# A change to a kernel

A Trainium2 kernel in raw Bass. Each change is traced through the code before it is run; then its result is given, and at the end why.

## The inputs

From the reference program:

~~~python
D_MODEL = 1024
BATCH = 1
SEQ = 512
DEPTH = 2
HEAD_DIM = 64
A_HEADS = 6
A_PATTERNS = ((128, 1), (512, 4), (2048, 16))
B_HEADS = 6
C_Q_HEADS = 6
C_KV_HEADS = 2
C_GROUP = C_Q_HEADS // C_KV_HEADS
C_WINDOW = 128
N_BRANCHES = 3
A_WIDTH = A_HEADS * HEAD_DIM
B_WIDTH = B_HEADS * HEAD_DIM
C_Q_WIDTH = C_Q_HEADS * HEAD_DIM
C_KV_WIDTH = C_KV_HEADS * HEAD_DIM
IN_SIZES = (A_WIDTH, A_WIDTH, A_WIDTH, B_WIDTH, B_WIDTH, B_WIDTH, B_HEADS,
            C_Q_WIDTH, C_KV_WIDTH, C_KV_WIDTH, N_BRANCHES * D_MODEL)
IN_COLS = sum(IN_SIZES)
BLOCK = 128
ROPE_THETA = 10000.0
RMS_EPS = 1e-6
NEG_INF = -1e30
PEER_HEADS = 8
PEER_DK = 256
PEER_DK_HALF = PEER_DK // 2
N_KEYS = 128
N_EXPERTS = N_KEYS * N_KEYS
PEER_TOPK = 16
PEER_CHUNK = 128
kernel_name = "hybrid_dilated_fox_swasink_peer"
_drawn_inputs = setup_inputs
def setup_inputs(seed: int = 0) -> dict:
    key = jax.random.key(seed)
    ks = jax.random.split(key, 18)
    f32 = jnp.float32
    def nrm(k, shape, scale):
        return jax.random.normal(k, shape, f32) * scale
    return {
        "x": nrm(ks[0], (BATCH, SEQ, D_MODEL), 1.0),
        "positions": jnp.broadcast_to(jnp.arange(SEQ, dtype=jnp.int32), (BATCH, SEQ)),
        "norm1_g": 1.0 + nrm(ks[1], (DEPTH, D_MODEL), 0.05),
        "w_in": nrm(ks[2], (DEPTH, D_MODEL, IN_COLS), D_MODEL ** -0.5),
        "b_forget": 2.0 + nrm(ks[3], (DEPTH, B_HEADS), 0.5),
        "sinks": nrm(ks[4], (DEPTH, C_Q_HEADS), 0.5),
        "b_gate": nrm(ks[5], (DEPTH, N_BRANCHES, D_MODEL), 0.1),
        "w_br_a": nrm(ks[6], (DEPTH, A_WIDTH, D_MODEL), A_WIDTH ** -0.5),
        "w_br_b": nrm(ks[7], (DEPTH, B_WIDTH, D_MODEL), B_WIDTH ** -0.5),
        "w_br_c": nrm(ks[8], (DEPTH, C_Q_WIDTH, D_MODEL), C_Q_WIDTH ** -0.5),
        "w_out": nrm(ks[9], (DEPTH, D_MODEL, D_MODEL), D_MODEL ** -0.5),
        "norm2_g": 1.0 + nrm(ks[10], (DEPTH, D_MODEL), 0.05),
        "peer_wq": nrm(ks[11], (DEPTH, D_MODEL, PEER_HEADS * PEER_DK), D_MODEL ** -0.5),
        "peer_k1": nrm(ks[12], (DEPTH, N_KEYS, PEER_DK_HALF), PEER_DK_HALF ** -0.5),
        "peer_k2": nrm(ks[13], (DEPTH, N_KEYS, PEER_DK_HALF), PEER_DK_HALF ** -0.5),
        "peer_u": nrm(ks[14], (DEPTH, N_EXPERTS, D_MODEL), D_MODEL ** -0.5),
        "peer_v": nrm(ks[15], (DEPTH, N_EXPERTS, D_MODEL), PEER_HEADS ** -0.5),
        "final_g": 1.0 + nrm(ks[16], (D_MODEL,), 0.05),
    }
def setup_inputs(seed=0):
    import zlib
    import numpy as np
    out = dict(_drawn_inputs(seed))
    spreads = {}
    factors = {'sinks': 5.131}
    for name, (base, spread) in spreads.items():
        noise = np.random.default_rng([zlib.crc32(name.encode()), seed]).standard_normal(out[name].shape)
        drawn = base * np.exp(spread * noise) if base else spread * noise
        out[name] = __import__('jax').numpy.asarray(drawn.astype(out[name].dtype))
    for name, factor in factors.items():
        out[name] = (out[name] * factor).astype(out[name].dtype)
    return out
~~~

## The kernel

This version passes the check below. Parts that the changes do not touch are left out, as marked.

~~~python
from contextlib import ExitStack
import numpy as np
import concourse.bass as bass
from concourse import mybir
ALU = mybir.AluOpType
ACT = mybir.ActivationFunctionType
F32 = mybir.dt.float32
F32R = mybir.dt.float32r
I32 = mybir.dt.int32
U32 = mybir.dt.uint32
AX = mybir.AxisListType
P = 128
T, D = 512, 1024
NT, NK = T // P, D // P
DH = 64
HEADS = 6
HP = HEADS // 2
TOPK = 16
PH = 8
RMS_EPS = 1e-6
# ... lines 21 to 42 left out
F_REPS = DH // F_COLS
F_HALF = F_REPS * F_COLS
F_ROWS = DH + F_HALF
STEPS = [(0, (0, 1)), (0, (2,)), (0, (3,)), (2, (0, 1)), (2, (2, 3)), (1, (0, 1)), (1, (2,)), (1, (3,))]
NW = len(STEPS)
NU = 2 * NT * BRANCHES
NG = BRANCHES
FIRST_OF, LAST_OF = (0, 3, 5), (2, 4, 7)
DEN_LINKS = sum(3 if br == 2 else 1 for br, _ in STEPS)
PROJ_BANK = 4
TURN_BANK, O_BANK, GATE_BANK = 2, 3, 4
OUT_BANK = (2, 3, 0, 1), (4, 5, 6, 7)
PRE_SLOTS = 2
SLOTS = PRE_SLOTS + 2 * NW
PROJ_GROUPS, PROJ_FIRST = PROJ_CHUNKS * NT * NK // 2, 5
EARLY_GROUPS, EARLY_FIRST, EARLY_LAST = EARLY * NK, 5, 5
SPLIT_HI_AT, SPLIT_LO_AT = {0: 0, 2: 1, 5: 2, 7: 3}, {1: 0, 3: 1, 6: 2, NW: 3}
BRANCH_COLS, MERGE_COLS = 2 * HP * P, (NK + HP) * P
LAST_HI_AT = {0: (0, 0, CW // 2), 1: (0, CW // 2, CW), 5: (1, 0, BRANCH_COLS)}
LAST_LO_AT = {2: (0, 0, CW // 2), 3: (0, CW // 2, CW), 6: (1, 0, BRANCH_COLS)}
# ... lines 63 to 68 stand in the diff
NEAR, FAR = 4, 4
CANDS = NEAR * TOPK + (TOPK - NEAR) * FAR
NDT = NT - 1
TD = NDT * P
ROWED = NT - 1
E = 32
TU = TD - E
KQ = P // E
E_TILE, E_ROWS = NDT - 1, slice(P - E, P)
G_RING, G_PER_STEP, G_TOK = 4, 3, 4
GROUPS = TU // G_TOK
G_STEPS = -(-GROUPS // G_PER_STEP)
G_SHORT = G_STEPS * G_PER_STEP - GROUPS
J_G = FIND_STEPS // 2
J_TAIL = J_G + G_STEPS // 2
SLICE = 32
SLICES = TU // SLICE
PER_SLICE = SLICE // G_TOK
V_LOADS, I_PER_LOAD = 16, 8
V_CHUNKS = C_V // V_LOADS
# ... lines 89 to 118 left out
        self.sem, self.n = sem, 0
# ... lines 120 to 124 left out
    def __init__(self, eng, sem, before, per, passed=None):
        self.eng, self.sem, self.before, self.per, self.n = eng, sem, before, per, 0
# ... lines 127 to 170 left out
def build(nc, a, out):
    DEPTH = a["bgate"].shape[1]
    act_d = nc.dram_tensor("act_d", (C_U, P, 2 * TU), F32, kind="Internal").ap()
    gate_d = nc.dram_tensor("gate_d", (SLICES, P, P * SLICE), F32, kind="Internal").ap()
    with ExitStack() as ctx:
        def sb(name, shape, dt=F32, to=ctx):
            return to.enter_context(nc.sbuf_tensor(name, shape, dt))
        def sem(name):
            return ctx.enter_context(nc.semaphore(name))
        ps = [ctx.enter_context(nc.psum_tensor(f"bank{i}", [P, T], F32)) for i in range(8)]
        h = sb("h", [P, NT, D])
        xT_hi, xT_lo = sb("xT_hi", [P, NK, T], F32R), sb("xT_lo", [P, NK, T], F32R)
        raw = [sb(f"raw{s}", [P, CW]) for s in range(2)]
        hi = [sb(f"hi{s}", [P, CW], F32R) for s in range(2)]
        lo = [sb(f"lo{s}", [P, CW], F32R) for s in range(2)]
        ident, iota = sb("ident_sb", [P, P]), sb("iota_sb", [P, P])
        spread = sb("spread_sb", [P, P])
        mask = {0: sb("mask_a", [P, T]), 1: sb("mask_b", [P, T]), 2: sb("mask_c", [P, 2 * P])}
        select = sb("select_sb", [P, 2 * P], F32R)
        keysT = sb("keysT", [P, DEPTH, 2, P])
        norm_g = sb("norm_g", [P, 2 * DEPTH, NK])
        final_g = raw[1][:, 0:D]
        bgate = sb("bgate_sb", [P, DEPTH, 3 * NK])
        bforget = sb("bforget_sb", [F_ROWS, DEPTH + 1])
        sink = sb("sink_sb", [P, DEPTH * HEADS])
        cos, sin = sb("cos", [P, NT, 32]), sb("sin", [P, NT, 32])
        pos_i, pos_f = sb("pos_i", [P, NT], I32), sb("pos_f", [P, NT])
        small = sb("small", [P, 3])
        eps, one, zero = (small[:, i:i + 1] for i in range(3))
# ... lines 200 to 205 stand in the diff
        oT_hi = sb("oT_hi", [P, HP * BRANCHES, T], F32R, mixer)
        oT_lo = sb("oT_lo", [P, HP * BRANCHES, T], F32R, mixer)
        heads = ExitStack()
        proj = sb("proj", [P, NT, F_COLS + PROJ_PARTS * PROJ_COLS], to=heads)
        to_pair = sb("to_pair", [P, 16], to=heads)
        v_ab = sb("v_ab", [P, NT, 2 * P], to=heads)
        kv = sb("kv", [P, NT, 4, 2, DH], to=heads)
        qT = {br: sb(f"qT{br}", [P, T], to=heads) for br in range(3)}
        kT = {br: sb(f"kT{br}", [P, T], to=heads) for br in range(3)}
        cum = sb("cum", [F_ROWS, T], F32R, heads)
        fg = sb("fg", [F_ROWS, 2, T], to=heads)
        lg = sb("lg", [P, LG_RING, 2, T], to=heads)
        f_cols = lg[:, 0, 0, 0:NT * F_HALF].rearrange("p (t c) -> p t c", t=NT)
        turned = sb("turned", [P, 2, NT // 2 * 6 * 32], to=heads)
        heads.close()
        merge = ExitStack()
        mg_hi, mg_lo = sb("mg_hi", [P, NK, T], F32R, merge), sb("mg_lo", [P, NK, T], F32R, merge)
        gates = sb("gates", [P, 2, T], to=merge)
        acc, part = sb("acc", [P, T], to=merge), sb("part", [P, T], to=merge)
        xs = sb("xs", [P, NT, D], to=merge)
# ... lines 226 to 233 left out
        x_row = sb("x_row", [P, D])
# ... lines 235 to 239 left out
        qhT = sb("qhT", [P, 2, 2, T], to=find)
# ... lines 241 to 254 left out
        rows = sb("rows", [P, NR + 1, D], to=table)
        x_e = y_e = rows[:, NR]
        scores = rows[:].rearrange("p r d -> p (r d)").rearrange("p (h b t n) -> p h b t n", h=PH, b=2, t=NT)
        slot_f, found_i = rows[:, 0], rows[:, 1].bitcast(U32)
        chosen = [rows[:, 2], rows[:, 3]]
        table.close()
        weigh = ExitStack()
        gate_in = sb("gate_in", [P, 2, SLICES, I_PER_LOAD, SLICE], to=weigh)
        w_lo, w_hi = sb("w_lo", [P, 2, 2, TU], F32R, weigh), sb("w_hi", [P, 2, 2, TU], F32R, weigh)
        act_in = sb("act_in", [P, 2, 2, TU], to=weigh)
        act_k = sb("act_k", [P, 2, 2, TU], to=weigh)
        yT = gate_in[:, 0].rearrange("p q i t -> p (q i t)").rearrange("p (k t) -> p k t", k=NK)
        weigh.close()
        first_in, ident_in, consts_in = sem("first_in"), sem("ident_in"), sem("consts_in")
        x_in = [sem(f"x_in{t}") for t in range(NT)]
        dve_passed, pool_passed, sp_passed, act_passed = (
            sem(n) for n in ("dve_passed", "pool_passed", "sp_passed", "act_passed"))
        raw_in = [sem(f"raw_in{s}") for s in range(2)]
        hi_done, lo_done, w_used = sem("hi_done"), sem("lo_done"), sem("w_used")
        hi0_done, lo0_done = sem("hi0_done"), sem("lo0_done")
        tables_link, tables_ready, angle_ready = sem("tables_link"), sem("tables_ready"), sem("angle_ready")
# ... lines 276 to 281 stand in the diff
            sem(n) for n in ("proj_ps", "proj_ev", "rope_link", "heads_ps", "heads_act", "heads_dve"))
        f_copied, f_ps, f_x, f_act, f_link, cum_hi, cum_lo = (
            sem(n) for n in ("f_copied", "f_ps", "f_x", "f_act", "f_link", "cum_hi", "cum_lo"))
        s_ps, mx_link, lg_done, ex_done, den_link, pn_done, tr_done, pt_done, pv_done, o_hi, o_lo = (
            sem(n) for n in ("s_ps", "mx_link", "lg_done", "ex_done", "den_link", "pn_done", "tr_done",
                             "pt_done", "pv_done", "o_hi", "o_lo"))
        gate_ps, br_ps, sig_done, gated, acc_link, mg_hi_done, mg_lo_done, out_ps = (
            sem(n) for n in ("gate_ps", "br_ps", "sig_done", "gated", "acc_link", "mg_hi_done", "mg_lo_done", "out_ps"))
        q_ev, sc_ps, sc_ev = sem("q_ev"), sem("sc_ps"), sem("sc_ev")
        topk_link, look_link, shift_ready, exp_ready, idx_done, g_done, idx_ps, idx_ev = (
            sem(n) for n in ("topk_link", "look_link", "shift_ready", "exp_ready", "idx_done", "g_done", "idx_ps", "idx_ev"))
        u0_ps, gelu0, gelu1 = sem("u0_ps"), sem("gelu0"), sem("gelu1")
        norm_in, x_row_done, ids_done, row_done = (sem(n) for n in ("norm_in", "x_row_done", "ids_done", "row_done"))
        row_gelu, row_weighed = sem("row_gelu"), sem("row_weighed")
        norm_e_in, e_link, e_gelu, e_weighed = (
            sem(n) for n in ("norm_e_in", "e_link", "e_gelu", "e_weighed"))
        v_ps, yT_act, yT_dve = sem("v_ps"), sem("yT_act"), sem("yT_dve")
        oh_act_link, oh_act_done = sem("oh_act_link"), sem("oh_act_done")
        rows_in = [sem(f"rows_in{r}") for r in range(NR)]
        act_out = [sem(f"act_out{s}") for s in range(2)]
        oh_done, g_ps, g_ev = sem("oh_done"), sem("g_ps"), sem("g_ev")
# ... lines 303 to 310 left out
        ident_loads = [(ident, a["ident"]), (norm_g, a["norm_g"])]
# ... lines 312 to 319 left out
        def _(sp):
# ... lines 321 to 375 left out
            for i, tt in enumerate(X_TILES[0]):
                sp.wait_ge(out_ready, i + 1)
                sp.dma_start(out[tt], xs[:, tt]).then_inc(stored, 16)
            sp.wait_ge(stored, 16 * NT)
        @block.gpsimd
        def _(pool):
# ... lines 382 to 387 left out
            for l in range(DEPTH):
# ... lines 389 to 397 left out
                def split_lo(p, s):
                    pool.wait_ge(hi_done, 2 * p + s + 1)
                    pool.tensor_tensor(lo[s][:], raw[s][:], hi[s][:].bitcast(F32), ALU.subtract).then_inc(lo_done, 1)
# ... lines 401 to 407 left out
                for c in HALVED:
                    s = c % 2
                    for i in range(2):
# ... lines 411 to 415 left out
                        pool.tensor_tensor(lo[s][:, half], raw[s][:, half], hi[s][:, half].bitcast(F32),
                                           ALU.subtract).then_inc(lo_done if i else lo0_done, 1)
# ... lines 418 to 427 left out
        def _(act):
            def split_hi(p, s, n=CW):
                act.wait_ge(raw_in[s], 16 * p + 16)
                act.wait_ge(w_used, 2 * p + s + 1)
                act.activation(hi[s][:, 0:n], raw[s][:, 0:n], ACT.Copy).then_inc(hi_done, 1)
            def ahead(p, s, n=CW):
                split_hi(p + s, 1 - s, n)
            def tile(tt):
                return slice(tt * P, tt * P + P)
            for dst, src in ident_loads:
                act.dma_start(dst[:], src).then_inc(ident_in, 16)
            act.sem_inc(q_ev, CR)
            act.sem_inc(sc_ev, CR)
            act.sem_inc(gelu0, 1)
            act.sem_inc(idx_ev, 1)
            act.sem_inc(gelu1, 1)
            act.sem_inc(g_ev, G_RING)
            for s in range(2):
                act.sem_inc(act_out[s], 16 * (KEPT // 2))
            def squares(q, first=0, end=NT):
                if first == 0:
                    act.activation(rms[:, 0:1], eps[:], ACT.Sqrt)
                link = Chain(act, square_link, 2 * NT * q + 2 * first, 2 * (end - first))
# ... lines 451 to 464 stand in the diff
                    act.wait_ge(eps_ready, 1)
                    squares(0)
                    split_hi(lp, 0, KVW)
                    act.wait_ge(ident_in, 16 * len(ident_loads))
                x_split_hi(2 * l)
                for s in range(KV_CHUNKS):
                    ahead(lp, s, CW if s else KVW)
                if l == 0:
                    act.wait_ge(first_in, 16 * len(first_loads))
                    act.activation(select[:], select_in[:], ACT.Copy)
                    act.wait_ge(angle_ready, 1)
                    act.activation(sin[:], sin[:], ACT.Sin)
                    act.activation(cos[:], cos[:], ACT.Sin).then_inc(tables_ready, 1)
                act.wait_ge(w_used, 2 * lp + KV_CHUNKS + CR)
                for tt in range(NT):
                    for copy in range(2):
                        last = act.activation(kv[:, tt, :, copy],
                                              ps[tt][:, 0:KV_COLS].rearrange("p (m d) -> p m d", m=4), ACT.Copy)
                last.then_inc(kv_ev, 1)
                def proj_evict(b, r, tt, with_f=False):
# ... lines 485 to 491 left out
                    act.activation(proj[:, tt, to], ps[PROJ_BANK + tt][:, 0:to.stop - to.start], ACT.Copy).then_inc(proj_ev, 1)
                for c in range(PROJ_CHUNKS):
                    p, s = lp + KV_CHUNKS // 2 + c // 2, c % 2
                    ahead(p, s)
                    if c == 3:
                        link = Chain(act, f_act, 2 * l, 2)
                        act.wait_ge(f_x, l + 1)
                        link(act.activation(fg[:, 1], fg[:, 1], ACT.Exp))
                        link(act.activation(fg[:, 1], fg[:, 1], ACT.Ln, bias=one[0:F_ROWS, 0:1]))
                        link.end()
                    if s == 1:
                        for tt in range(NT):
                            if c == 3 and tt == NT - 1:
                                act.wait_ge(f_link, 4 * l + 4)
                                act.activation(cum[:], fg[:, 1], ACT.Copy).then_inc(cum_hi, 1)
                            proj_evict(l * HP, c // 2, tt, True)
                act.wait_ge(consts_in, CONSTS)
                def attention(hp, last):
                    b = l * HP + hp
                    for x in (1, 3, 5):
                        act.wait_ge(heads_ps, 6 * b + x + 1)
                        act.activation(kT[TRANSPOSED[x][1]][:], ps[HB[x]][:], ACT.Copy).then_inc(heads_act, 1)
                    for w in range(NW + 1):
                        if w < NW:
                            act.wait_ge(lg_done, NW * b + w + 1)
                            for x, _, bl, first in parts(w):
                                for hh in range(2):
                                    u = units(w).start + 2 * x + hh
                                    weights = lg[:, w % LG_RING, hh, first * P:(first + len(bl)) * P]
                                    done = act.activation(weights, weights, ACT.Exp, bias=nmx[:, u:u + 1], accum_out=den[:, u:u + 1])
# ... lines 522 to 525 left out
                        for hh in range(2 if w > 0 else 0):
# ... lines 527 to 529 left out
                            act.activation(lg[:, v % LG_RING, hh, 0:nk], ps[TURN_BANK][:, 0:nk], ACT.Copy).then_inc(pt_done, 1)
# ... lines 531 to 542 left out
                def tasks(hp, w, last):
                    if last and w in LAST_HI_AT:
# ... lines 545 to 549 left out
                        done = act.activation(hi[s][:, part], raw[s][:, part], ACT.Copy)
# ... lines 551 to 555 left out
                def o_hi_split(b, hp, g):
                    act.wait_ge(pv_done, NW * b + LAST_OF[g] + 2)
                    act.activation(oT_hi[:, bass.ds(hp * 3 + STEPS[LAST_OF[g]][0], 1), :].rearrange("p o t -> p (o t)"),
                                   ps[O_BANK][:], ACT.Copy).then_inc(o_hi, 1)
# ... lines 560 to 562 left out
                for M in range(C_MRG):
# ... lines 564 to 571 left out
                    act.activation(gates[:, M % 2], ps[GATE_BANK + M % 4][:], ACT.Sigmoid,
                                   bias=bgate[:, l, M:M + 1]).then_inc(sig_done, 1)
# ... lines 574 to 576 left out
                    if br == 2:
                        act.wait_ge(acc_link, 2 * (l * NK + cb) + 2)
                        act.activation(mg_hi[:, cb], acc[:], ACT.Copy).then_inc(mg_hi_done, 1)
# ... lines 580 to 583 left out
                def q_evac(n, s):
                    act.wait_ge(w_used, 2 * (lp + P_WQ) + n + 1 + CR)
                    act.wait_ge(sc_ps, l * PH + n + 1)
                    for half in range(2):
                        last = act.activation(qhT[:, s, half], ps[2 * s + half][:], ACT.Copy)
                    last.then_inc(q_ev, 1)
                def s_evac(n, s):
                    act.wait_ge(sc_ps, l * PH + n + 1 + CR)
                    for half in range(2):
                        last = act.activation(scores[:, n, half], ps[4 + 2 * s + half][:].rearrange("p (a n) -> p a n", a=NT), ACT.Copy)
# ... lines 594 to 606 left out
                def gelu(j, s, which, kept=False):
                    k, dst = l * C_U + 2 * j + s, act_k if kept else act_s
                    if which == 0:
# ... lines 610 to 612 left out
                        elif not (isinstance(j, int) and j == l == 0):
# ... lines 614 to 623 left out
                def hi_half(c, i):
# ... lines 625 to 630 left out
                    act.activation(hi[s][:, half], raw[s][:, half], ACT.Copy).then_inc(hi_done if i else hi0_done, 1)
                for st in range(FIND_STEPS):
# ... lines 633 to 642 left out
                    for tt in IDX_AT.get(st, ()):
                        act.wait_ge(idx_ps, l * NDT + tt + 2)
                        act.activation(idx1T[:, tile(tt)], ps[2 + tt][:, 0:P], ACT.Copy)
                        act.activation(idx2T[:, tile(tt)], ps[2 + tt][:, P:2 * P], ACT.Copy)
                        act.activation(gT[:, tile(tt)], ps[2 + tt][:, 2 * P:3 * P], ACT.Copy).then_inc(idx_ev, 1)
                    store_act(st // 2, st % 2)
                def g_evac(q):
# ... lines 650 to 655 left out
                    act.activation(dst, src, ACT.Copy).then_inc(g_ev, 1)
# ... lines 657 to 659 left out
                def onehots(q, n):
                    slot = q % G_RING
                    act.wait_ge(g_ps, l * GROUPS + q + 1)
                    for r in range(G_TOK):
                        t = q * G_TOK + r
                        last = act.activation(onehot[:, slot, r, 1], iota[:], ACT.Square, scale=-1.0, bias=idx2T[:, t:t + 1])
                    last.then_inc(oh_act_link, 1)
                    act.wait_ge(oh_act_link, n)
                    act.activation(onehot[:, slot, :, 1], onehot[:, slot, :, 1], ACT.Relu, scale=-1.0,
                                   bias=one[:, 0:1]).then_inc(oh_act_done, 1)
# ... lines 670 to 689 left out
                def weights_hi(k, s):
                    act.wait_ge(prod_done, l * C_V + k + 1)
                    act.wait_ge(w_used, 2 * (lp + P_V) + k + 1)
                    act.activation(w_hi[:, s], acts_of(k, s), ACT.Copy).then_inc(w_hi_done, 1)
# ... lines 694 to 723 left out
                for x in range(0, NK, 2):
                    act.wait_ge(v_ps, NK * l + x + 1)
                    act.activation(yT[:, V_BLOCKS[x]], ps[V_BLOCKS[x]][:, 0:TU], ACT.Copy).then_inc(yT_act, 1)
                squares(2 * l + 2, 1)
        @block.vector
        def _(dve):
            def split_lo(p, s, n=CW):
                dve.wait_ge(hi_done, 2 * p + s + 1)
                dve.tensor_tensor(lo[s][:, 0:n], raw[s][:, 0:n], hi[s][:, 0:n].bitcast(F32), ALU.subtract).then_inc(lo_done, 1)
# ... lines 733 to 739 left out
            dve.memset(eps[:], RMS_EPS).then_inc(eps_ready, 1)
            def angles():
                link = Chain(dve, tables_link, 0, 12)
                dve.wait_ge(zeros_ready, 1)
                link(dve.memset(one[:], 1.0))
                dve.wait_ge(first_in, 16 * len(first_loads))
                link(dve.tensor_copy(pos_f[:], pos_i[:]))
                link(dve.tensor_tensor(sin[:], bc(pos_f[:], 2, 32), sin[:], ALU.mult))
                turns = v_ab[:, 0, 0:P].rearrange("p (a b) -> p a b", a=NT)
                link(dve.tensor_scalar(turns, sin[:], 1.0 / TWO_PI, ROUND, ALU.mult, ALU.add))
                link(dve.tensor_scalar(turns, turns, ROUND, None, ALU.subtract))
                for c in PI_PARTS:
                    link(dve.scalar_tensor_tensor(out=sin[:], in0=turns, scalar=-c, in1=sin[:], op0=ALU.mult, op1=ALU.add))
                link(dve.tensor_scalar(sin[:], sin[:], -PI_BELOW, PI_BELOW, ALU.max, ALU.min))
                link(dve.tensor_scalar(turns, sin[:], TWO_PI / 4, -TWO_PI, ALU.is_gt, ALU.mult))
                link(dve.scalar_tensor_tensor(out=cos[:], in0=sin[:], scalar=TWO_PI / 4, in1=turns, op0=ALU.add, op1=ALU.add))
                link(dve.tensor_scalar(cos[:], cos[:], -PI_BELOW, PI_BELOW, ALU.max, ALU.min))
                link.end()
                dve.sem_inc(angle_ready, 1)
            def row_scale(q, i):
                tt = X_TILES[q % 2][i]
                dve.wait_ge(square_link, 2 * NT * q + 2 * i + 2)
                dve.reciprocal(rstd[:, tt:tt + 1], rms[:, tt:tt + 1]).then_inc(rstd_link, 1)
                dve.wait_ge(rstd_link, NT * q + i + 1)
                if q < 2 * DEPTH:
                    dve.tensor_scalar(xs[:, tt], h[:, tt], rstd[:, tt:tt + 1], None, ALU.mult).then_inc(xs_done, 1)
                else:
                    dve.wait_ge(final_in, 16)
# ... lines 768 to 777 stand in the diff
                dve.tensor_tensor(oT_lo[:, o, :].rearrange("p o t -> p (o t)"), ps[O_BANK][:],
                                  oT_hi[:, o, :].rearrange("p o t -> p (o t)").bitcast(F32),
                                  ALU.subtract).then_inc(o_lo, 1)
            found, looked = Count(topk_link), Count(look_link)
            for l in range(DEPTH):
                lp = l * PAIRS
                if l == 0:
                    for i in range(NT):
                        row_scale(0, i)
                    split_lo(lp, 0, KVW)
                x_split_lo(2 * l)
                def rotate(link, rot, n, op):
                    ts = slice(op // 6 * 2, op // 6 * 2 + 2)
                    t1, t2 = rot[:, ts, :, 0], rot[:, ts, :, 1]
                    s_b, c_b = bc(sin[:, ts], 2, n), bc(cos[:, ts], 2, n)
                    t1s, t2s = (turned[:, i, 0:2 * n * 32].rearrange("p (t r d) -> p t r d", t=2, r=n) for i in range(2))
                    dst, a_, b_, how = ((t2s, t2, s_b, ALU.mult), (t1s, t1, s_b, ALU.mult), (t1, t1, c_b, ALU.mult),
                                        (t2, t2, c_b, ALU.mult), (t1, t1, t2s, ALU.subtract), (t2, t2, t1s, ALU.add))[op % 6]
                    link(dve.tensor_tensor(dst, a_, b_, how))
                for s in range(KV_CHUNKS):
                    ahead(lp, s, CW if s else KVW)
# ... lines 799 to 809 left out
                link = Chain(dve, rope_link, 12 * l * HP, 12)
                f_chain = Chain(dve, f_link, 4 * l, 4)
                for c in range(PROJ_CHUNKS):
                    if c == 3:
                        dve.wait_ge(consts_in, CONSTS)
                        if l == 0:
                            dve.tensor_scalar(sink[:], sink[:], -1.0, None, ALU.mult).then_inc(sink_link, 1)
                            dve.wait_ge(sink_link, 1)
                        dve.wait_ge(f_ps, l + 1)
                        f_chain(dve.tensor_scalar(fg[:, 0], ps[F_BANK][0:F_ROWS, :], bforget[:, l:l + 1], None, ALU.add))
                        f_chain(dve.scalar_tensor_tensor(out=fg[:, 1], in0=fg[:, 0], scalar=-1.0, in1=fg[:, 0],
                                                         op0=ALU.mult, op1=ALU.min))
# ... lines 822 to 827 left out
                    for op in range(6 * (c - 2), 6 * (c - 1)) if c >= 2 else ():
                        rotate(link, rot, 6, op)
                link.end()
                dve.wait_ge(f_act, 2 * l + 2)
                f_chain(dve.scalar_tensor_tensor(out=fg[:, 0], in0=fg[:, 0], scalar=0.0, in1=fg[:, 1],
                                                 op0=ALU.min, op1=ALU.subtract))
                f_chain(dve.tensor_tensor_scan(fg[:, 1], fg[:, 0], zero[0:F_ROWS].broadcast_to([F_ROWS, T]), 0.0, ALU.add, ALU.add))
                f_chain.end()
                def attention(hp, last):
# ... lines 837 to 843 left out
                    def maxima(w):
# ... lines 845 to 847 left out
                        for hh in range(2):
                            wait_alone(dve, s_ps, 2 * (NW * b + w) + hh + 1, dve_passed)
                            for x, _, bl, first in parts(w):
                                u, of, nk = two.start + 2 * x + hh, slice(first * P, (first + len(bl)) * P), len(bl) * P
                                m = mask[br][:, 2 * P - nk:] if br == 2 else mask[br][:, T - nk:]
                                dve.tensor_tensor_reduce(lg[:, w % LG_RING, hh, of], ps[hh][:, of], m, SCALE, -3e38,
                                                         ALU.add, ALU.max, mx[:, u:u + 1]).then_inc(mx_link, 1)
                        dve.wait_ge(mx_link, NU * b + two.stop)
                        if br == 2:
                            each = [t[:, two].rearrange("p (x h) -> p x h", h=2) for t in (mx, nmx, esink)]
                            sinks = bc(nsink, 1, len(STEPS[w][1]))
                            den_chain(dve.scalar_tensor_tensor(out=each[1], in0=each[0], scalar=-1.0, in1=sinks,
                                                               op0=ALU.mult, op1=ALU.min))
                            dve.tensor_tensor(each[2], each[1], sinks, ALU.subtract).then_inc(lg_done, 1)
                        else:
                            dve.tensor_scalar(nmx[:, two], mx[:, two], -1.0, None, ALU.mult).then_inc(lg_done, 1)
                    def scaled(w):
                        two = units(w)
                        dve.wait_ge(ex_done, NW * b + w + 1)
                        if STEPS[w][0] == 2:
                            den_chain(dve.tensor_tensor(den[:, two], den[:, two], esink[:, two], ALU.add))
                        den_chain(dve.reciprocal(rden[:, two], den[:, two]))
                        for hh in range(2):
                            for x, _, bl, first in parts(w):
                                u = two.start + 2 * x + hh
                                weights = lg[:, w % LG_RING, hh, first * P:(first + len(bl)) * P]
                                done = dve.tensor_scalar(weights, weights, rden[:, u:u + 1], None, ALU.mult)
# ... lines 875 to 878 left out
                    for w in range(NW):
# ... lines 880 to 894 left out
                        elif w >= 1 and not ended:
                            scaled(w - 1)
                        if last and w in LAST_LO_AT:
# ... lines 898 to 901 left out
                            done = dve.tensor_tensor(lo[s][:, part], raw[s][:, part], hi[s][:, part].bitcast(F32), ALU.subtract)
# ... lines 903 to 913 left out
                dve.scalar_tensor_tensor(out=cum[:], in0=cum[:].bitcast(F32), scalar=bforget[:, DEPTH:DEPTH + 1], in1=fg[:, 1],
                                         op0=ALU.mult, op1=ALU.add).then_inc(cum_lo, 1)
# ... lines 916 to 918 left out
                for M in range(C_MRG):
# ... lines 920 to 927 left out
                    dst = acc if br == 0 else part
                    dve.tensor_tensor(dst[:], gates[:, M % 2], ps[M % 2][:], ALU.mult).then_inc(gated, 1)
                    dve.wait_ge(gated, l * C_MRG + M + 1 + CR)
                    if br > 0:
                        dve.tensor_tensor(acc[:], acc[:], part[:], ALU.add).then_inc(acc_link, 1)
                        dve.wait_ge(acc_link, 2 * (l * NK + cb) + br)
                    if br == 2:
                        dve.wait_ge(mg_hi_done, l * NK + cb + 1)
                        dve.tensor_tensor(mg_lo[:, cb], acc[:], mg_hi[:, cb].bitcast(F32), ALU.subtract).then_inc(mg_lo_done, 1)
                        dve.wait_ge(mg_lo_done, l * NK + cb + 1)
                for n in range(C_OUT):
                    s = n % 2
                    ahead(lp + P_OUT + n // 2, s)
                    for tt in range(NT if s else 0):
                        r = n // 2
                        if tt < NT - 1:
                            dve.wait_ge(out_ps, (NT - 1) * (OUT_PARTS * l + r) + tt + 1)
                        else:
                            dve.wait_ge(w_used, 2 * (lp + P_OUT) + n + 1 + CR)
                        hv = h[:, tt, r * T:(r + 1) * T]
# ... lines 948 to 955 stand in the diff
                dve.wait_ge(xs_done, NT * (2 * l + 2))
                dve.tensor_tensor(x_row[:], x_row[:], xs[:, ROWED], ALU.mult).then_inc(x_row_done, 1)
                dve.wait_ge(x_row_done, l + 1)
                def top16(rows, src, v, i, rest):
                    at = {}
                    for r in rows:
                        at[r] = found(dve.max(v(r)[:, 0:8], src(r)))
                    for r in rows:
                        dve.wait_ge(topk_link, at[r])
                        dve.max_index(i(r)[:, 0:8], v(r)[:, 0:8], src(r))
                    for r in rows:
                        at[r] = found(dve.match_replace(rest(r), v(r)[:, 0:8], src(r), -3e38))
                    for r in rows:
                        dve.wait_ge(topk_link, at[r])
                        at[r] = found(dve.max(v(r)[:, 8:16], rest(r)))
                    for r in rows:
                        dve.wait_ge(topk_link, at[r])
                        found(dve.max_index(i(r)[:, 8:16], v(r)[:, 8:16], rest(r)))
                halves = [(tt, half) for tt in range(NT) for half in range(2)]
                for hd in range(PH):
# ... lines 976 to 981 left out
                    found(dve.tensor_tensor(cand[:, :, 0:near].rearrange("p t (a b) -> p t a b", a=NEAR),
                                            bc(vals[:, :, 0, 0:NEAR], 3, TOPK), bc(vals[:, :, 1], 2, NEAR), ALU.add))
                    found(dve.tensor_tensor(cand[:, :, near:].rearrange("p t (a b) -> p t a b", a=far),
                                            bc(vals[:, :, 0, NEAR:], 3, FAR), bc(vals[:, :, 1, 0:FAR], 2, far), ALU.add))
# ... lines 986 to 991 left out
                dve.tensor_tensor(g_, s_, bc(s_[:, :, 0], 2, TOPK), ALU.subtract).then_inc(shift_ready, 1)
# ... lines 993 to 1000 left out
                looked(dve.tensor_scalar(far_a, far_a, NEAR * TOPK // FAR - NEAR, 0, ALU.subtract, ALU.max))
# ... lines 1002 to 1030 left out
                looked(dve.tensor_reduce(g_sum[:], g_, AX.X, ALU.add))
# ... lines 1032 to 1036 left out
                dve.tensor_tensor(g_, g_, bc(g_sum[:], 2, TOPK), ALU.mult).then_inc(g_done, 1)
                dve.wait_ge(idx_done, NT * (l + 1))
                looked(dve.tensor_scalar(idx_t[:, ROWED, 0], idx_t[:, ROWED, 0], P * l, None, ALU.add))
                dve.wait_ge(look_link, looked.n)
                dve.scalar_tensor_tensor(out=ids[:], in0=idx_t[:, ROWED, 0], scalar=P, in1=idx_t[:, ROWED, 1],
                                         op0=ALU.mult, op1=ALU.add).then_inc(ids_done, 1)
# ... lines 1043 to 1046 left out
                for kq in range(KQ):
                    dve.tensor_copy(g_e[quarter(kq)], g_t[E_ROWS, E_TILE, quarter(kq)])
                    part_ids = dve.scalar_tensor_tensor(
                        out=w_e[quarter(kq)], in0=idx_t[E_ROWS, E_TILE, 0, quarter(kq)], scalar=P,
                        in1=idx_t[E_ROWS, E_TILE, 1, quarter(kq)], op0=ALU.mult, op1=ALU.add)
                extra(part_ids)
                dve.tensor_scalar(ids_e[:], w_e[:], P * P * l, None, ALU.add).then_inc(ids_done, 1)
                def extra_tokens():
                    dve.wait_ge(norm_e_in, 16 * (l + 1))
                    extra(dve.scalar_tensor_tensor(out=x_e[E_ROWS], in0=h[E_ROWS, E_TILE], scalar=rstd[E_ROWS, E_TILE:E_TILE + 1],
                                                   in1=x_e[E_ROWS], op0=ALU.mult, op1=ALU.mult))
# ... lines 1058 to 1060 left out
                def row_op(n):
# ... lines 1062 to 1065 left out
                    if n < E:
                        last = dve.tensor_tensor_reduce(row, row, x_e, 1.0, 0.0, ALU.mult, ALU.add, act_e[:, n:n + 1])
                    elif n < U_ROW_OPS:
                        last = dve.tensor_tensor_reduce(row, row, x_row[:], 1.0, 0.0, ALU.mult, ALU.add, act_row[:, k])
                    elif n < U_ROW_OPS + E:
                        k = slice(n - U_ROW_OPS, n - U_ROW_OPS + 1)
                        dve.wait_ge(row_done, ROW_OPS * l + n)
                        if n == U_ROW_OPS:
                            dve.wait_ge(e_weighed, l + 1)
                            last = dve.tensor_scalar(y_e, row, w_e[:, k], None, ALU.mult)
                        else:
                            last = dve.scalar_tensor_tensor(out=y_e, in0=row, scalar=w_e[:, k], in1=y_e, op0=ALU.mult, op1=ALU.add)
                    else:
                        dve.wait_ge(row_done, ROW_OPS * l + n)
                        last = dve.scalar_tensor_tensor(out=h[:, ROWED], in0=row, scalar=w_row[:, k], in1=h[:, ROWED],
                                                        op0=ALU.mult, op1=ALU.add)
                    last.then_inc(row_done, 1)
                def weigh_rows():
                    dve.wait_ge(row_gelu, l + 1)
                    dve.tensor_tensor(w_row[:], w_row[:], g_row[:], ALU.mult).then_inc(row_weighed, 1)
                    dve.wait_ge(row_weighed, l + 1)
                wait_alone(dve, idx_ev, NDT * (l + 1) + 1, dve_passed)
                def weigh_step(c):
# ... lines 1089 to 1098 left out
                    dve.tensor_tensor(a_, a_, g_in, ALU.mult).then_inc(prod_done, 1)
                def weigh_lo(c):
                    s, k = c % 2, l * C_V + c
                    dve.wait_ge(w_hi_done, k + 1)
                    dve.tensor_tensor(w_lo[:, s], acts_of(c, s), w_hi[:, s].bitcast(F32), ALU.subtract).then_inc(w_done, 1)
                n = 0
                for st in range(C_U - FIND_STEPS):
                    p, s = lp + P_U + J_G + st // 2, st % 2
                    if st == E_WEIGH:
                        dve.wait_ge(e_gelu, l + 1)
                        dve.tensor_tensor(w_e[:], w_e[:], g_e[:], ALU.mult).then_inc(e_weighed, 1)
                    for b in range(G_PER_STEP if st < G_STEPS else 0):
# ... lines 1111 to 1118 left out
                        for r in range(G_TOK):
                            t = slice(q * G_TOK + r, q * G_TOK + r + 1)
                            last = dve.tensor_scalar(o[:, r, 0], iota[:], idx1T[:, t], gT[:, t], ALU.is_equal, ALU.mult)
# ... lines 1122 to 1156 left out
                for tt in range(NDT):
                    dve.wait_ge(y_ps, NDT * l + tt + 1)
                    for nh in range(2):
                        hv = h[:, tt, nh * T:(nh + 1) * T]
                        last = dve.tensor_tensor(hv, hv, ps[2 + 2 * tt + nh][:], ALU.add)
# ... lines 1162 to 1165 left out
        def _(pe):
# ... lines 1167 to 1176 left out
                pe.matmul(dst, a_[0], b_[0], start=first, stop=False)
                pe.matmul(dst, a_[0], b_[1], start=False, stop=False)
                return pe.matmul(dst, a_[1], b_[0], start=False, stop=last)
            def chunk(s, width, k):
                return [x[:, 0:k * width].rearrange("p (k c) -> p k c", k=k) for x in (hi[s], lo[s])]
            def at(pair, *ix):
                return [x[(slice(None), *ix)] for x in pair]
            xT = (xT_hi, xT_lo)
            def tile(tt):
                return slice(tt * P, tt * P + P)
            def x_transposes(q, half):
                opened = []
                for i, tt in enumerate(X_TILES[half]):
                    if i > 0 and X_BANKS[half][i]:
                        pe.wait_ge(h_done, NT * q + (i + 1 if half else NT))
                    for e in X_TILES[half][:i]:
                        for k in X_BANKS[half][i]:
                            pe.transpose(ps[k][:, tile(e)], xs[:, e, tile(k)], ident[:])
                    pe.wait_ge(xs_done, NT * q + i + 1)
                    opened += X_BANKS[half][i]
                    for k in sorted(opened):
# ... lines 1198 to 1203 stand in the diff
                for s in range(KV_CHUNKS):
                    take(lp, s)
                    w = chunk(s, KV_COLS, NK // 2)
                    for n in range(NT):
                        pe.wait_ge(x_lo, NK * 2 * l + s * NK // 2 + n + 1)
                        for k, tt in [(k, n) for k in range(n)] + [(n, tt) for tt in range(n + 1)]:
                            last = product(ps[tt][:, 0:KV_COLS], at(xT, s * NK // 2 + k, tile(tt)), at(w, k),
                                           s == 0 and k == 0, s == 1 and k == NK // 2 - 1)
                    last.then_inc(w_used, 1)
                def proj_groups(hp, first, end, beside=None):
                    b = l * HP + hp
                    for g in range(first, end):
                        c, tt, k = g // 16, g // 4 % 4, g % 4
                        s = c % 2
                        if g % 16 == 0:
                            take(lp + KV_CHUNKS // 2 + hp * (PROJ_CHUNKS // 2) + c // 2, s)
                        if beside is not None and c == 0 and k == 0:
                            bank_free(beside, tt)
                        if c == 2 and k == 0:
                            pe.wait_ge(proj_ev, 2 * NT * b + tt + 1)
                        cols = proj_part(c // 2, beside is None)
# ... lines 1225 to 1229 left out
                        elif s == 1 and k == 3:
# ... lines 1231 to 1241 left out
                def bank_free(b, i):
                    if i == 0:
                        pe.wait_ge(heads_act, 3 * b + 2)
                    elif i == 1:
                        pe.wait_ge(heads_dve, 3 * b + 3)
                    elif i == 2:
# ... lines 1248 to 1370 left out
                for n in range(C_OUT):
                    s = n % 2
                    take(lp + P_OUT + n // 2, s)
                    w = chunk(s, T, NK // 2)
# ... lines 1375 to 1386 left out
                def queries(j, s, first=False):
# ... lines 1388 to 1390 left out
                    for half in range(2):
                        for k in range(NK):
                            if first:
                                pe.wait_ge(x_lo, NK * (2 * l + 1) + max(k, half) + 1)
# ... lines 1395 to 1415 left out
                def experts(j, s, i, first=0, end=NK, halved=None):
                    k = l * C_U + 2 * j + s
                    if first == 0:
                        if halved is not None and i == 0:
                            pe.wait_ge(lo0_done, len(HALVED) * l + halved - 1)
                        elif halved is not None or i == 0:
# ... lines 1422 to 1500 left out
                for tt in range(NDT):
                    if tt == NDT - 1:
                        pe.wait_ge(row_done, ROW_OPS * l + U_ROW_OPS + E)
                        for nh in range(2):
                            pe.matmul(ps[2 * NDT + nh][:], spread[:], y_e[:, nh * T:(nh + 1) * T], start=True, stop=True)
# ... lines 1506 to 1511 left out
def constants():
    t, s = np.arange(P)[:, None], np.arange(T)[None, :]
    dist = t + (T - P) - s
# ... lines 1515 to 1531 left out
def layout(x, positions, norm1_g, w_in, b_forget, sinks, b_gate, w_br_a, w_br_b, w_br_c, w_out, norm2_g,
# ... lines 1533 to 1536 left out
    for name, size in (("qa", A), ("ka", A), ("va", A), ("qb", A), ("kb", A), ("vb", A), ("f", HEADS),
                       ("qc", A), ("kc", 2 * DH), ("vc", 2 * DH), ("gate", 3 * D)):
# ... lines 1539 to 1542 left out
    for l in range(depth):
        n = l * 2 * PAIRS
        w = w_in[l].reshape(NK, P, -1)
        both = np.concatenate([w[:, :, at[name]:at[name] + 2 * DH] for name in ("kc", "vc")], axis=2)
        both = both.reshape(KV_CHUNKS, NK // 2, P, KV_COLS).transpose(0, 2, 1, 3)
# ... lines 1548 to 1573 left out
        stream[n:n + C_OUT] = w_out[l].reshape(2, NK // 2, P, OUT_PARTS, T).transpose(3, 0, 2, 1, 4).reshape(C_OUT, P, CW)
# ... lines 1575 to 1579 left out
        stream[n:n + C_V] = np.roll(peer_v[l].reshape(C_V, 2, P, D), KEPT, axis=0).transpose(0, 2, 1, 3).reshape(C_V, P, CW)
# ... lines 1581 to 1586 left out
    out = {
        "stream": stream,
        "x": x.reshape(NT, P, D).transpose(1, 0, 2),
        "pos": positions.reshape(NT, P).T,
        "norm_g": norms.transpose(2, 0, 1),
        "final_g": np.broadcast_to(final_g, (P, D)),
        "norm_rows": np.broadcast_to(norm2_g[:, None], (depth, P, D)),
        "u_rows": peer_u.reshape(-1, D),
        "v_rows": peer_v.reshape(-1, D),
# ... lines 1596 to 1601 left out
def kernel(**inputs):
# ... lines 1603 to 1608 left out
    out = nc.dram_tensor("out", (NT, P, D), F32, kind="ExternalOutput").ap()
    build(nc, aps, out)
    r = run_bass_kernel_spmd(nc, [{f"in_{k}": v for k, v in arrays.items()}], core_ids=[0])
    return r.results[0]["out"].reshape(1, T, D)
~~~

## The check

Each version is built for the chip and then run in the instruction-level simulator with its race detector on. The run must end, and the outputs must be finite and agree with the reference within bounds. A version can fail by a data race, a semaphore race, a deadlock, NaN or inf, wrong values, a read of memory that it has not written, or a refusal by the build. The simulator fills memory that was never written with NaN and refuses most reads of bytes that still belong to an earlier tile.

## Change 1, to the kernel above

~~~diff
--- before.py
+++ after.py
@@ -63,6 +63,7 @@
 EVICT_AT = {3: [(0, 0), (0, 1)], 4: [(0, 2), (0, 3)], 7: [(1, 0)], 8: [(1, 1), (1, 2), (1, 3)]}
 ROPE_AT = (5, 6, 7)
 X_TILES = (3, 0, 1, 2), (0, 1, 2, 3)
+X_SOON, X_CUT = 2, (2 * P, 3 * P)
 X_BANKS = ((0, 1), (2, 3, 4, 5, 6, 7), (), ()), ((0, 1, 2, 3, 4), (5,), (6,), (7,))
 FIND_STEPS = 14
 EXP_STEP, IDX_AT = 7, {13: (0, 1, 2)}
@@ -200,6 +201,7 @@
         ss, rms, rstd = sb("ss", [P, NT]), sb("rms", [P, NT]), sb("rstd", [P, NT])
         mx, nmx = sb("mx", [P, NU]), sb("nmx", [P, NU])
         den, esink, rden = sb("den", [P, NU]), sb("esink", [P, NU]), sb("rden", [P, NU])
+        half_ss, half_eps = den[:, 0:1], den[:, 1:2]
         to_line = sb("to_line", [P, 16])
         mixer = ExitStack()
         to_block = sb("to_block", [P, 96], to=mixer)
@@ -276,6 +278,8 @@
         zeros_ready, eps_ready = sem("zeros_ready"), sem("eps_ready")
         h_done, square_link, rstd_link, xs_done, x_ps, x_hi, x_lo = (
             sem(n) for n in ("h_done", "square_link", "rstd_link", "xs_done", "x_ps", "x_hi", "x_lo"))
+        x_soon, x_soon_hi = sem("x_soon"), sem("x_soon_hi")
+        h_half, half_square, half_bias = sem("h_half"), sem("half_square"), sem("half_bias")
         kv_flat = kv[:].rearrange("p t m c d -> p t (m c d)")
         kv_ev, kv_link, v_copied, sink_link = sem("kv_ev"), sem("kv_link"), sem("v_copied"), sem("sink_link")
         proj_ps, proj_ev, rope_link, heads_ps, heads_act, heads_dve = (
@@ -451,14 +455,26 @@
                 for i, tt in list(enumerate(X_TILES[q % 2]))[first:end]:
                     if q == 0:
                         act.wait_ge(x_in[tt], 16)
+                    begin, bias = 0, eps[:, 0:1]
+                    if q % 2 and i == NT - 1:
+                        begin, bias = T, half_eps
+                        act.wait_ge(h_half, q // 2 + 1)
+                        act.activation(xs[:, tt, 0:T], h[:, tt, 0:T], ACT.Square, accum_out=half_ss).then_inc(half_square, 1)
                     act.wait_ge(h_done, NT * q + i + 1)
-                    link(act.activation(xs[:, tt], h[:, tt], ACT.Square, accum_out=ss[:, tt:tt + 1]))
-                    link(act.activation(rms[:, tt:tt + 1], ss[:, tt:tt + 1], ACT.Sqrt, scale=1.0 / D, bias=eps[:, 0:1]))
+                    link(act.activation(xs[:, tt, begin:], h[:, tt, begin:], ACT.Square, accum_out=ss[:, tt:tt + 1]))
+                    if begin:
+                        act.wait_ge(half_bias, q // 2 + 1)
+                    link(act.activation(rms[:, tt:tt + 1], ss[:, tt:tt + 1], ACT.Sqrt, scale=1.0 / D, bias=bias))
                 link.end()
             def x_split_hi(q):
+                cut = X_CUT[q % 2]
+                for k in range(X_SOON):
+                    act.wait_ge(x_soon, X_SOON * q + k + 1)
+                    act.activation(xT_hi[:, k, 0:cut], ps[k][:, 0:cut], ACT.Copy, scale=norm_g[:, q, k:k + 1]).then_inc(x_soon_hi, 1)
                 for k in range(NK):
+                    start = cut if k < X_SOON else 0
                     act.wait_ge(x_ps, NK * q + k + 1)
-                    act.activation(xT_hi[:, k], ps[k][:], ACT.Copy, scale=norm_g[:, q, k:k + 1]).then_inc(x_hi, 1)
+                    act.activation(xT_hi[:, k, start:], ps[k][:, start:], ACT.Copy, scale=norm_g[:, q, k:k + 1]).then_inc(x_hi, 1)
             for l in range(DEPTH):
                 lp = l * PAIRS
                 if l == 0:
@@ -768,10 +784,17 @@
                     dve.scalar_tensor_tensor(out=xs[:, tt], in0=h[:, tt], scalar=rstd[:, tt:tt + 1], in1=final_g,
                                              op0=ALU.mult, op1=ALU.mult).then_inc(out_ready, 1)
             def x_split_lo(q):
+                cut = X_CUT[q % 2]
+                for k in range(X_SOON):
+                    dve.wait_ge(x_soon_hi, X_SOON * q + k + 1)
+                    dve.scalar_tensor_tensor(out=xT_lo[:, k, 0:cut], in0=ps[k][:, 0:cut], scalar=norm_g[:, q, k:k + 1],
+                                             in1=xT_hi[:, k, 0:cut].bitcast(F32), op0=ALU.mult, op1=ALU.subtract)
                 for k in range(NK):
+                    start = cut if k < X_SOON else 0
                     dve.wait_ge(x_hi, NK * q + k + 1)
-                    dve.scalar_tensor_tensor(out=xT_lo[:, k], in0=ps[k][:], scalar=norm_g[:, q, k:k + 1],
-                                             in1=xT_hi[:, k].bitcast(F32), op0=ALU.mult, op1=ALU.subtract).then_inc(x_lo, 1)
+                    dve.scalar_tensor_tensor(out=xT_lo[:, k, start:], in0=ps[k][:, start:], scalar=norm_g[:, q, k:k + 1],
+                                             in1=xT_hi[:, k, start:].bitcast(F32), op0=ALU.mult,
+                                             op1=ALU.subtract).then_inc(x_lo, 1)
             def o_split_lo(b, hp, g):
                 o = bass.ds(hp * 3 + STEPS[LAST_OF[g]][0], 1)
                 dve.wait_ge(o_hi, NG * b + g + 1)
@@ -948,8 +971,13 @@
                         last = dve.tensor_tensor(hv, hv, ps[OUT_BANK[r][tt]][:], ALU.add)
                         if r == OUT_PARTS - 1:
                             last.then_inc(h_done, 1)
+                            if tt == NT - 1:
+                                dve.wait_ge(half_square, l + 1)
+                                dve.tensor_scalar(half_eps, half_ss, 1.0 / D, RMS_EPS, ALU.mult, ALU.add).then_inc(half_bias, 1)
                             if tt > 0:
                                 row_scale(2 * l + 1, tt - 1)
+                        elif tt == NT - 1:
+                            last.then_inc(h_half, 1)
                 row_scale(2 * l + 1, NT - 1)
                 x_split_lo(2 * l + 1)
                 dve.wait_ge(norm_in, 16 * (l + 1))
@@ -1198,6 +1226,8 @@
                         last = pe.transpose(ps[k][:, tile(tt)], xs[:, tt, tile(k)], ident[:])
                         if i == NT - 1:
                             last.then_inc(x_ps, 1)
+                        elif i == NT - 2 and k < X_SOON:
+                            last.then_inc(x_soon, 1)
             with pe.Fori(0, DEPTH) as l:
                 lp = l * PAIRS
                 x_transposes(2 * l, 0)
~~~

### Trace

1. The diff, hunk by hunk.
- Hunk 1: constants `X_SOON = 2`, `X_CUT = (256, 384)`.
- Hunk 2: `half_ss`, `half_eps` alias `den[:, 0:1]` and `den[:, 1:2]`.
- Hunk 3: five new semaphores: `x_soon`, `x_soon_hi`, `h_half`, `half_square`, `half_bias`.
- Hunk 4: `squares` splits the Square of the last tile for odd q at column T = 512. `x_split_hi` reads `ps[0]`, `ps[1]` columns `0:cut` early on `x_soon`, and the rest on `x_ps`.
- Hunk 5: `x_split_lo` makes the same split on VectorE, reading `ps[k]` and `xT_hi`.
- Hunk 6: VectorE writes `half_eps`, increments `half_bias` and `h_half`.
- Hunk 7: TensorE increments `x_soon` at i = NT-2 = 2 for k < 2.

2. Counts of `x_soon`. In `x_transposes`, half 0 opens banks (0,1) at i=0 and 2..7 at i=1; half 1 opens 0..4, then 5, 6, 7. At i=2 banks 0 and 1 are in `sorted(opened)` in both halves, so there are two increments per q. The waits `X_SOON * q + k + 1` give 1, 2 for q=0, then 3, 4, up to 7, 8 for q=3. They match, with one engine as source. `x_soon_hi` counts the same way. `x_ps` still gets 8 per q.

3. Is the early slice written when it is read? Half 0 has the tile order (3, 0, 1, 2). After i=2, tiles 3, 0, 1 are in banks 0 and 1, and `0:256` covers tiles 0 and 1. Half 1 has the order (0, 1, 2, 3); after i=2 columns `0:384` hold tiles 0, 1, 2. The late slices `256:` (tiles 2, 3) and `384:` (tile 3) are read after `x_ps`. Every byte read is written first, and early plus late cover all 512 columns.

4. Is bank 0 kept from TensorE while ScalarE reads it early? Run q=0.
- TensorE, i=2: `pe.transpose(ps[0][:, 128:256], ...)` raises `x_soon` to 1, `ps[1]` raises it to 2, then banks 2..7.
- TensorE, i=3: `X_BANKS[0][3]` is empty, so the only wait is `pe.wait_ge(xs_done, NT * q + i + 1)` = 4. Then `pe.transpose(ps[0][:, 256:384], xs[:, 2, tile(0)], ident[:])`.
- ScalarE: `act.wait_ge(x_soon, 1)`, then `act.activation(xT_hi[:, k, 0:cut], ps[k][:, 0:cut], ...)` reads `ps[0][:, 0:256]` on all 128 partitions.
- `xs_done` = 4 comes from `row_scale(0, 3)` on VectorE, which stands before `split_lo(lp, 0, KVW)` and `x_split_lo(0)`. It waits on `square_link`, which ScalarE raises in `squares(0)`, before `x_split_hi(0)`. So it carries no news of the early read.
- The printed `x_transposes` has no wait on `x_soon_hi` or `x_lo` between i=2 and i=3. The early read itself does not wait on `x_ps`.

The ScalarE read of `ps[0][:, 0:256]` and the TensorE write of `ps[0][:, 256:384]` are unordered. Each `ps[i]` is [128, 512] fp32, 2 KiB per partition, one bank. The Trainium skill, PSUM — Partial Sum Buffer, states that two engines on one bank and quadrant collide even at disjoint columns, and that PSUM is to be guarded by bank, not address. Both accesses span all four quadrants. This is a bank conflict on the first norm, and the missing order does not depend on timing.

5. The same for VectorE. `dve.wait_ge(x_soon_hi, 1)`, then the read of `ps[0][:, 0:256]`. It follows ScalarE's early read of that bank, but has no order against the i=3 transpose into `ps[0][:, 256:384]`. It also has no `then_inc`, while ScalarE goes on to `ps[0][:, 256:]` after `act.wait_ge(x_ps, 1)` alone. The same skill page counts a ScalarE read against a VectorE read of one bank as a collision. That is a second and a third unordered pair. Bank 1 repeats all three.

6. Later trips. For q=1, i=3 opens bank 7 and waits `h_done` at 4+4 = 8 and `xs_done` at 8, both raised by VectorE before `x_split_lo(1)`. The transpose into `ps[0][:, 384:512]` is again unordered against the early reads of `0:384`. q=2 and q=3 repeat this.

7. Completion of the early `xT_lo` write. TensorE waits `x_lo`, raised by the later VectorE instruction for the same k. The PSUM page gives the VectorE queue as strict FIFO; it does not state in those words that the earlier write has landed, so this point stays open. It comes after step 4 in any case.

8. `h_half`, `half_square`, `half_bias`. `hv = h[:, tt, r * T:(r + 1) * T]` with D = 1024 gives r = 0, 1; `OUT_PARTS` itself is left out. At r=0, tt=3 `h_half` rises once per layer; ScalarE waits `q // 2 + 1` = 1 for q=1 and 2 for q=3. `squares(2 * l + 2, 1)` has even q, so it skips the branch. Cycle test for l=0: ScalarE reaches i=3 after `h_done` = 7 (tt=2, r=1), and `h_half` is already 1. It squares the half and raises `half_square`. VectorE at tt=3 raises `h_done` to 8, waits `half_square` ≥ 1, raises `half_bias`. ScalarE waits `h_done` ≥ 8, squares, waits `half_bias` ≥ 1, takes the root. No wait depends on a later one, provided the odd `squares` call, which is left out, blocks on nothing further.

9. Arithmetic. The root computes ss/1024 + `half_eps`, where ss covers columns 512..1023 and `half_eps` = `half_ss`/1024 + 1e-6. The sum equals the full mean square plus eps. The link count per tile stays 2. `half_ss` is written by the half Square before VectorE reads it, under `half_square`; `half_eps` is read under `half_bias`. Operands are fp32 SBUF [128, 1], legal as accumulator output and bias.

10. Aliasing of `den` and the write to `xs[:, 3, 0:512]`. The half Square waits `h_half`, raised by VectorE after its attention reads of `den` in program order, through many intervening waits in the merge loop. VectorE later rewrites `xs[:, 3]` in `row_scale` after `square_link`, and after its own wait on `half_square`. The next layer's Exp rewrites `den` after `lg_done`, far past the root. Whether `xs` bytes shared with the `heads` group are free is decided by lines left out.

11. Semaphore total. Five are added to a list of about a hundred printed names, against the 256 that the Trainium skill, Trainium Kernel Development and Optimization, gives per core. No SBUF or PSUM space is added.

12. Weighing. Counts, coverage and arithmetic hold, and no deadlock shows. The fault met first is in step 4: at q=0 the early ScalarE read of bank 0 has no order against the last-tile transpose into that bank, and no printed line closes it. The VectorE pairs of step 5 follow directly. The bytes are disjoint, so a detector that tracked only addresses would let the run through with right values; the check names bank conflicts as races. The forecast is a data race in PSUM bank 0.

Verdict before the run: it fails with a data race (chance of passing: 14 in 100).

### Result

The version failed with a data race.

~~~text
PsumBankConflict: PSUM bank conflict (core 0): PE WRITE(bank0) and the earlier Activation READ(bank0) both use PSUM bank 0, partitions 0-31, and nothing orders them: the earlier instruction is Activation instruction #13 and engine PE is only synchronized with Activation instructions through #11.
Prior Instruction I-4352 : ACT Activation wait:S[x_soon]>=1 out=[dt.float32r@xT_hi_set:[[4096, 128], [1, 256]]] in=[dt.float32@bank0_set:[[512, 128], [1, 256]], 0, dt.float32@norm_g_set:[[32, 128], [1, 1]], 0] func=ActivationFunctionType.Copy  update:S[x_soon_hi]++1
Current Instruction I-16214 :  PE Matmult wait:S[xs_done]>=R[PE_tmp_16182] out=[dt.float32@bank0_set+256:[[512, 128], [1, 128]]] in=[dt.float32@ident_sb_set:[[128, 128], [1, 128]], dt.float32@xs_set+2048:[[4096, 128], [1, 128]]] start_tensor_calc=True stop_tensor_calc=True is_transpose=True tile_size=(128, 128) tile_position=(0, 0)  update:S[x_ps]++1
~~~

## Trying a fix

Step 4 found it: Activation #13 reads columns 0:256 of bank 0, and the PE transpose at column 256 knows ACT only through #11. The repair must hold PE until both early readers finish; an increment on VectorE's early read covers ACT too and closes steps 5 and 7.

~~~diff
--- before.py
+++ after.py
@@ -279,5 +279,5 @@
         h_done, square_link, rstd_link, xs_done, x_ps, x_hi, x_lo = (
             sem(n) for n in ("h_done", "square_link", "rstd_link", "xs_done", "x_ps", "x_hi", "x_lo"))
-        x_soon, x_soon_hi = sem("x_soon"), sem("x_soon_hi")
+        x_soon, x_soon_hi, x_soon_lo = sem("x_soon"), sem("x_soon_hi"), sem("x_soon_lo")
         h_half, half_square, half_bias = sem("h_half"), sem("half_square"), sem("half_bias")
         kv_flat = kv[:].rearrange("p t m c d -> p t (m c d)")
@@ -789,5 +789,6 @@
                     dve.wait_ge(x_soon_hi, X_SOON * q + k + 1)
                     dve.scalar_tensor_tensor(out=xT_lo[:, k, 0:cut], in0=ps[k][:, 0:cut], scalar=norm_g[:, q, k:k + 1],
-                                             in1=xT_hi[:, k, 0:cut].bitcast(F32), op0=ALU.mult, op1=ALU.subtract)
+                                             in1=xT_hi[:, k, 0:cut].bitcast(F32), op0=ALU.mult,
+                                             op1=ALU.subtract).then_inc(x_soon_lo, 1)
                 for k in range(NK):
                     start = cut if k < X_SOON else 0
@@ -1224,4 +1225,6 @@
                     opened += X_BANKS[half][i]
                     for k in sorted(opened):
+                        if i == NT - 1 and k < X_SOON:
+                            pe.wait_ge(x_soon_lo, X_SOON * q + k + 1)
                         last = pe.transpose(ps[k][:, tile(tt)], xs[:, tt, tile(k)], ident[:])
                         if i == NT - 1:
~~~

PE writes the last tile into banks 0 and 1 only after x_soon_lo, which follows x_soon_hi; x_ps then carries that order to ACT's late read. VectorE raises two counts per norm, matching the waits up to 8. The early reads need only i = 2 transposes, so no cycle shows. One semaphore is added. The left-out odd squares call and the aliasing of den and xs remain the risk. Chance of passing: 86 in 100.

The patched version passed the check.

The run confirms that ordering the last transposes into banks 0 and 1 after both early readers closes the fault in the simulator; the patched version was not run on a chip. The patch cures it and keeps the early split. It gives up an overlap: TensorE works in order, so its last transposes into all eight banks wait for VectorE's early read of bank 0, which stands after `row_scale` of the last tile.

## Why change 1 failed

The deciding rule comes from the Trainium skill, PSUM — Partial Sum Buffer: two engines may not use one bank and quadrant at once, even at disjoint columns. Before the change ScalarE read `ps[k][:]` only after `x_ps`, raised by the last transpose into that bank, and VectorE followed on `x_hi`.

A chip would be harmed whenever the two overlap: that page reports a collision error and mostly wrong read data (not run for this kernel).

The trace in hindsight. Step 4 decided it and holds. One clause of step 12 is false: the check as printed lists data races but does not name bank conflicts among them; only the message shows that they are reported. The VectorE pairs of step 5 and the later trips of step 6 are not reported in the message; the patched version orders them too. Step 7 no longer rests on queue order: VectorE's early instruction raises `x_soon_lo` itself, and TensorE waits on it before the last transpose into that bank. Steps 8 and 10 rested on left-out lines (`OUT_PARTS`, the odd `squares` call, the sharing of `xs`); the patched version keeps the split Square and the `den` aliases and passes, which settles those doubts for the simulator only. The doubt in step 12 is settled: the detector tracks banks.

To carry over. When a PSUM evacuation is moved earlier to read the finished columns of a tile, list every access by another engine, write or read, still to come in that bank and quadrant, and find the wait that orders each against the early read. Disjoint columns within one bank and quadrant do not separate two engines.
